# Sample memory-attention scores: per-head sums of six of the eight samples moved from VectorE to ScalarE, with the product buffers laid out anew

A Trainium2 kernel in raw Bass, reviewed for correctness before it was run.

## The reference

~~~python
import math
import jax, jax.numpy as jnp
from jax import lax
import numpy as np
D_MODEL = 1024
BATCH = 1
SEQ = 256
DEPTH = 1
DEC_BATCH = 8
DEC_SEQ = 1
PAST_LEN = 2048
PAGE_SIZE = 128
N_MEM = 256
CHUNK = 128
A_GROUPS = 4
A_GROUP_DIM = 128
A_WIDTH = A_GROUPS * A_GROUP_DIM
B_PAIRS = ((128, 1), (512, 4), (2048, 16))
B_HEADS_PER_GROUP = 4
B_HEADS = B_HEADS_PER_GROUP * len(B_PAIRS)
B_HEAD_DIM = 64
B_WIDTH = B_HEADS * B_HEAD_DIM
B_OUT = B_HEADS_PER_GROUP * B_HEAD_DIM
BAND_BLOCK = 128
C_HEADS = 4
C_HEAD_DIM = 128
C_WIDTH = C_HEADS * C_HEAD_DIM
N_BRANCH = 3
REL_BUCKETS = 32
REL_MAX_DIST = 2048
N_EXPERTS = 32
TOP_K = 4
D_FF = D_MODEL
SWIGLU_LIMIT = 7.0
SWIGLU_ALPHA = 1.702
MOE_BLOCK = 128
EPS = 1e-6
NEG_INF = -1e30
IN_SPLITS = (B_WIDTH, 2 * B_WIDTH, 3 * B_WIDTH, 3 * B_WIDTH + A_WIDTH, 3 * B_WIDTH + 2 * A_WIDTH, 3 * B_WIDTH + 2 * A_WIDTH + C_WIDTH)
IN_WIDTH = 3 * B_WIDTH + 2 * A_WIDTH + C_WIDTH + N_BRANCH * D_MODEL
kernel_name = 'hybrid_gmlp_dilated_moe_step'
def rmsnorm(x, g):
    xf = x.astype(jnp.float32)
    xf = xf * lax.rsqrt(jnp.mean(xf * xf, axis=-1, keepdims=True) + EPS)
    return (xf * g.astype(jnp.float32)).astype(x.dtype)
def layernorm(x, g, b):
    xf = x.astype(jnp.float32)
    xc = xf - jnp.mean(xf, axis=-1, keepdims=True)
    xf = xc * lax.rsqrt(jnp.mean(xc * xc, axis=-1, keepdims=True) + EPS)
    return (xf * g.astype(jnp.float32) + b.astype(jnp.float32)).astype(x.dtype)
def t5_bucket(dist):
    dist = np.maximum(np.asarray(dist), 0)
    max_exact = REL_BUCKETS // 2
    log_ratio = np.log(np.maximum(dist, max_exact) / max_exact) / math.log(REL_MAX_DIST / max_exact)
    large = np.minimum(max_exact + (log_ratio * (REL_BUCKETS - max_exact)).astype(np.int32), REL_BUCKETS - 1)
    return np.where(dist < max_exact, dist, large).astype(np.int32)
def chunk_spatial_gate(u, v, w_spatial, b_spatial):
    b, t, g, c = v.shape
    n_chunks = -(-t // CHUNK)
    vp = jnp.pad(v, ((0, 0), (0, n_chunks * CHUNK - t), (0, 0), (0, 0))).reshape(b, n_chunks, CHUNK, g, c)
    w_causal = jnp.where(np.tril(np.ones((CHUNK, CHUNK), bool)), w_spatial, 0.0)
    s = jnp.einsum('gij,bnjgc->bnigc', w_causal, vp) + b_spatial.T[:, :, None]
    return u * s.reshape(b, n_chunks * CHUNK, g, c)[:, :t]
def mixer_inputs(x, norm_mix, w_in, ln_v_g, ln_v_b, w_spatial, b_spatial):
    b, t, _ = x.shape
    h = rmsnorm(x, norm_mix)
    q_b, k_b, v_b, z_u, z_v, q_c, gate_logits = jnp.split(h @ w_in, IN_SPLITS, axis=-1)
    u = jax.nn.gelu(z_u).reshape(b, t, A_GROUPS, A_GROUP_DIM)
    v = layernorm(jax.nn.gelu(z_v), ln_v_g, ln_v_b).reshape(b, t, A_GROUPS, A_GROUP_DIM)
    a_out = chunk_spatial_gate(u, v, w_spatial, b_spatial).reshape(b, t, A_WIDTH)
    heads = (b, t, B_HEADS, B_HEAD_DIM)
    return (q_b.reshape(heads), k_b.reshape(heads), v_b.reshape(heads),
            q_c.reshape(b, t, C_HEADS, C_HEAD_DIM), gate_logits, a_out, v)
def dilated_band_attention(q, k, v, bias_table, window, dilation):
    b, s, h, hd = q.shape
    n = s // dilation
    reach = window // dilation
    blk = BAND_BLOCK
    nb = -(-n // blk)
    def subseq(t, front):
        t = t.reshape(b, n, dilation, h, hd).transpose(0, 2, 1, 3, 4)
        return jnp.pad(t, ((0, 0), (0, 0), (front, nb * blk - n), (0, 0), (0, 0)))
    def band(t):
        tb = subseq(t, blk).reshape(b, dilation, nb + 1, blk, h, hd)
        return jnp.concatenate([tb[:, :, :-1], tb[:, :, 1:]], axis=3)
    qb = subseq(q, 0).reshape(b, dilation, nb, blk, h, hd)
    kb, vb = band(k), band(v)
    steps = np.arange(blk)[:, None] + blk - np.arange(2 * blk)[None, :]
    key_idx = np.arange(nb)[:, None, None] * blk + np.arange(2 * blk)[None, None, :] - blk
    mask = ((steps >= 0) & (steps <= reach))[None] & (key_idx >= 0)
    bias = jnp.transpose(bias_table[t5_bucket(np.clip(steps, 0, reach) * dilation)], (2, 0, 1))
    logits = jnp.einsum('brnqhc,brnkhc->brnhqk', qb, kb).astype(jnp.float32) / math.sqrt(hd)
    logits = jnp.where(mask[:, None], logits + bias.astype(jnp.float32), NEG_INF)
    lse = jax.nn.logsumexp(logits, axis=-1)
    p = jnp.exp(logits - lse[..., None])
    out = jnp.einsum('brnhqk,brnkhc->brnqhc', p.astype(v.dtype), vb)
    out = out.reshape(b, dilation, nb * blk, h, hd)[:, :, :n].transpose(0, 2, 1, 3, 4).reshape(b, s, h, hd)
    lse = lse.transpose(0, 1, 2, 4, 3).reshape(b, dilation, nb * blk, h)[:, :, :n].transpose(0, 2, 1, 3).reshape(b, s, h)
    return out, lse
def dilated_cached_attention(q, kv_all, bias_table, window, dilation):
    b, t, h, hd = q.shape
    l = kv_all.shape[1] - t
    steps = np.arange(window // dilation + 1)
    idx = l + np.arange(t)[:, None] - steps[None, :] * dilation
    valid = idx >= 0
    kv = kv_all[:, np.maximum(idx, 0)]
    bias = bias_table[t5_bucket(steps * dilation)].T.astype(jnp.float32)
    logits = jnp.einsum('bthc,btjhc->bhtj', q, kv[:, :, :, 0]).astype(jnp.float32) / math.sqrt(hd)
    logits = jnp.where(valid[None, None], logits + bias[:, None, :], NEG_INF)
    lse = jax.nn.logsumexp(logits, axis=-1)
    p = jnp.exp(logits - lse[..., None])
    out = jnp.einsum('bhtj,btjhc->bthc', p.astype(q.dtype), kv[:, :, :, 1])
    return out, lse.transpose(0, 2, 1)
def combine_by_denominator(outs, lses):
    w = jax.nn.softmax(jnp.stack(lses), axis=0)
    o = jnp.einsum('gbth,gbthc->bthc', w.astype(outs[0].dtype), jnp.stack(outs))
    return o.reshape(o.shape[0], o.shape[1], B_OUT)
def memory_kv(mem, norm_mem, w_mem_kv):
    b, m, _ = mem.shape
    return (rmsnorm(mem, norm_mem) @ w_mem_kv).reshape(b, m, 2, C_HEADS, C_HEAD_DIM)
def memory_attention(q, mem_kv):
    b, t = q.shape[:2]
    logits = jnp.einsum('bthc,bmhc->bhtm', q, mem_kv[:, :, 0]).astype(jnp.float32) / math.sqrt(C_HEAD_DIM)
    p = jax.nn.softmax(logits, axis=-1)
    out = jnp.einsum('bhtm,bmhc->bthc', p.astype(q.dtype), mem_kv[:, :, 1])
    return out.reshape(b, t, C_WIDTH)
def merge_branches(x, a_out, b_out, c_out, gate_logits, w_branch_a, w_branch_b, w_branch_c, w_out):
    gates = jax.nn.sigmoid(gate_logits.reshape(*gate_logits.shape[:-1], N_BRANCH, D_MODEL))
    merged = (gates[..., 0, :] * (a_out @ w_branch_a) + gates[..., 1, :] * (b_out @ w_branch_b)
              + gates[..., 2, :] * (c_out @ w_branch_c))
    return x + merged @ w_out
def moe_swiglu(h, w_router, b_router, w_gate_up, b_gate_up, w_down, b_down):
    lead = h.shape[:-1]
    xt = h.reshape(-1, D_MODEL)
    n_tok = xt.shape[0]
    n_rows = n_tok * TOP_K
    logits = (xt @ w_router + b_router).astype(jnp.float32)
    top_vals, top_idx = lax.top_k(logits, TOP_K)
    gates = jax.nn.softmax(top_vals, axis=-1)
    flat_e = top_idx.reshape(-1)
    order = jnp.argsort(flat_e)
    sorted_e = flat_e[order]
    counts = jnp.bincount(flat_e, length=N_EXPERTS)
    padded = (counts + MOE_BLOCK - 1) // MOE_BLOCK * MOE_BLOCK
    start = jnp.cumsum(counts) - counts
    pend = jnp.cumsum(padded)
    dest = (pend - padded)[sorted_e] + jnp.arange(n_rows) - start[sorted_e]
    n_blocks = -(-(n_rows + N_EXPERTS * (MOE_BLOCK - 1)) // MOE_BLOCK)
    cap = n_blocks * MOE_BLOCK
    x_disp = jnp.zeros((cap, D_MODEL), xt.dtype).at[dest].set(xt[order // TOP_K])
    block_expert = jnp.clip(jnp.searchsorted(pend, jnp.arange(n_blocks) * MOE_BLOCK, side='right'), 0, N_EXPERTS - 1)
    def expert_block(args):
        xb, e = args
        gate, up = jnp.split(xb @ w_gate_up[e] + b_gate_up[e], 2, axis=-1)
        gate = jnp.minimum(gate, SWIGLU_LIMIT)
        up = jnp.clip(up, -SWIGLU_LIMIT, SWIGLU_LIMIT)
        act = gate * jax.nn.sigmoid(SWIGLU_ALPHA * gate) * (up + 1.0)
        return act @ w_down[e] + b_down[e]
    y_disp = lax.map(expert_block, (x_disp.reshape(n_blocks, MOE_BLOCK, D_MODEL), block_expert))
    y_sorted = y_disp.reshape(cap, D_MODEL)[dest]
    y_rows = jnp.zeros((n_rows, D_MODEL), y_sorted.dtype).at[order].set(y_sorted)
    y = jnp.einsum('nk,nkd->nd', gates.astype(y_rows.dtype), y_rows.reshape(n_tok, TOP_K, D_MODEL))
    return y.reshape(*lead, D_MODEL)
def channel_mixer(x, norm_ffn, w_router, b_router, w_gate_up, b_gate_up, w_down, b_down):
    return x + moe_swiglu(rmsnorm(x, norm_ffn), w_router, b_router, w_gate_up, b_gate_up, w_down, b_down)
def setup_inputs(seed: int = 0) -> dict:
    key = jax.random.key(seed)
    ks = iter(jax.random.split(key, 32))
    def nrm(shape, scale=1.0):
        return scale * jax.random.normal(next(ks), shape, jnp.float32)
    def gain(shape):
        return 1.0 + nrm(shape, 0.02)
    win_caches = [nrm((DEPTH, DEC_BATCH, min(w, PAST_LEN), 2, B_HEADS_PER_GROUP, B_HEAD_DIM)) for w, _ in B_PAIRS]
    return {
        'x_prompt': nrm((BATCH, SEQ, D_MODEL)),
        'x_sample': nrm((DEC_BATCH, DEC_SEQ, D_MODEL)),
        'cache_win0_kv': win_caches[0],
        'cache_win1_kv': win_caches[1],
        'cache_win2_kv': win_caches[2],
        'cache_mem_kv': nrm((DEPTH, DEC_BATCH, N_MEM, 2, C_HEADS, C_HEAD_DIM)),
        'mem_prompt': nrm((BATCH, N_MEM, D_MODEL)),
        'rel_bias': nrm((REL_BUCKETS, B_HEADS), 0.5),
        'norm_mix': gain((DEPTH, D_MODEL)),
        'norm_mem': gain((DEPTH, D_MODEL)),
        'w_in': nrm((DEPTH, D_MODEL, IN_WIDTH), D_MODEL ** -0.5),
        'ln_v_g': gain((DEPTH, A_WIDTH)),
        'ln_v_b': nrm((DEPTH, A_WIDTH), 0.02),
        'w_spatial': nrm((DEPTH, A_GROUPS, CHUNK, CHUNK), 0.5 * CHUNK ** -0.5),
        'b_spatial': 1.0 + nrm((DEPTH, A_GROUPS, CHUNK), 0.1),
        'w_mem_kv': nrm((DEPTH, D_MODEL, 2 * C_WIDTH), D_MODEL ** -0.5),
        'w_branch_a': nrm((DEPTH, A_WIDTH, D_MODEL), A_WIDTH ** -0.5),
        'w_branch_b': nrm((DEPTH, B_OUT, D_MODEL), B_OUT ** -0.5),
        'w_branch_c': nrm((DEPTH, C_WIDTH, D_MODEL), C_WIDTH ** -0.5),
        'w_out': nrm((DEPTH, D_MODEL, D_MODEL), D_MODEL ** -0.5),
        'norm_ffn': gain((DEPTH, D_MODEL)),
        'w_router': nrm((DEPTH, D_MODEL, N_EXPERTS), D_MODEL ** -0.5),
        'b_router': nrm((DEPTH, N_EXPERTS), 0.01),
        'w_gate_up': nrm((DEPTH, N_EXPERTS, D_MODEL, 2 * D_FF), D_MODEL ** -0.5),
        'b_gate_up': nrm((DEPTH, N_EXPERTS, 2 * D_FF), 0.02),
        'w_down': nrm((DEPTH, N_EXPERTS, D_FF, D_MODEL), D_FF ** -0.5),
        'b_down': nrm((DEPTH, N_EXPERTS, D_MODEL), 0.02),
        'norm_final': gain((D_MODEL,)),
    }
def reference(x_prompt, x_sample, cache_win0_kv, cache_win1_kv, cache_win2_kv, cache_mem_kv, mem_prompt,
              rel_bias, norm_mix, norm_mem, w_in, ln_v_g, ln_v_b, w_spatial, b_spatial, w_mem_kv,
              w_branch_a, w_branch_b, w_branch_c, w_out, norm_ffn, w_router, b_router,
              w_gate_up, b_gate_up, w_down, b_down, norm_final):
    caches = (cache_win0_kv, cache_win1_kv, cache_win2_kv)
    xp, xs = x_prompt, x_sample
    t_p = x_prompt.shape[1]
    win_p = [[] for _ in B_PAIRS]
    win_s = [[] for _ in B_PAIRS]
    mem_p, chunk_s = [], []
    for layer in range(DEPTH):
        mix_w = (norm_mix[layer], w_in[layer], ln_v_g[layer], ln_v_b[layer], w_spatial[layer], b_spatial[layer])
        merge_w = (w_branch_a[layer], w_branch_b[layer], w_branch_c[layer], w_out[layer])
        ffn_w = (norm_ffn[layer], w_router[layer], b_router[layer], w_gate_up[layer], b_gate_up[layer],
                 w_down[layer], b_down[layer])
        q_b, k_b, v_b, q_c, gate_logits, a_out, _ = mixer_inputs(xp, *mix_w)
        kv_b = jnp.stack([k_b, v_b], axis=2)
        outs, lses = [], []
        for g, (window, dilation) in enumerate(B_PAIRS):
            hs = slice(g * B_HEADS_PER_GROUP, (g + 1) * B_HEADS_PER_GROUP)
            o, l = dilated_band_attention(q_b[:, :, hs], k_b[:, :, hs], v_b[:, :, hs], rel_bias[:, hs], window, dilation)
            outs.append(o)
            lses.append(l)
            win_p[g].append(kv_b[:, t_p - min(window, t_p):, :, hs])
        mem_kv = memory_kv(mem_prompt, norm_mem[layer], w_mem_kv[layer])
        mem_p.append(mem_kv)
        xp = merge_branches(xp, a_out, combine_by_denominator(outs, lses), memory_attention(q_c, mem_kv),
                            gate_logits, *merge_w)
        xp = channel_mixer(xp, *ffn_w)
        q_b, k_b, v_b, q_c, gate_logits, a_out, v_rows = mixer_inputs(xs, *mix_w)
        kv_b = jnp.stack([k_b, v_b], axis=2)
        outs, lses = [], []
        for g, (window, dilation) in enumerate(B_PAIRS):
            hs = slice(g * B_HEADS_PER_GROUP, (g + 1) * B_HEADS_PER_GROUP)
            kv_all = jnp.concatenate([caches[g][layer], kv_b[:, :, :, hs]], axis=1)
            o, l = dilated_cached_attention(q_b[:, :, hs], kv_all, rel_bias[:, hs], window, dilation)
            outs.append(o)
            lses.append(l)
            n_all = kv_all.shape[1]
            win_s[g].append(kv_all[:, n_all - min(window, n_all):])
        chunk_s.append(v_rows)
        xs = merge_branches(xs, a_out, combine_by_denominator(outs, lses), memory_attention(q_c, cache_mem_kv[layer]),
                            gate_logits, *merge_w)
        xs = channel_mixer(xs, *ffn_w)
    y_prompt = rmsnorm(xp, norm_final)
    y_sample = rmsnorm(xs, norm_final)
    return (y_prompt, y_sample,
            jnp.stack(win_p[0]), jnp.stack(win_p[1]), jnp.stack(win_p[2]), jnp.stack(mem_p),
            jnp.stack(win_s[0]), jnp.stack(win_s[1]), jnp.stack(win_s[2]), jnp.stack(chunk_s))
_drawn_inputs = setup_inputs
def setup_inputs(seed=0):
    import zlib
    import numpy as np
    out = dict(_drawn_inputs(seed))
    spreads = {}
    factors = {'norm_mem': 2.837,
     'ln_v_b': 7.742,
     'b_gate_up': 5.429,
     'b_down': 6.248,
     'norm_final': 29.684,
     'ln_v_g': 7.247}
    for name, (base, spread) in spreads.items():
        noise = np.random.default_rng([zlib.crc32(name.encode()), seed]).standard_normal(out[name].shape)
        drawn = base * np.exp(spread * noise) if base else spread * noise
        out[name] = __import__('jax').numpy.asarray(drawn.astype(out[name].dtype))
    for name, factor in factors.items():
        out[name] = (out[name] * factor).astype(out[name].dtype)
    return out
~~~

## The kernel before

This version passed the check below.

Parts that the change does not touch are left out, as marked.

~~~python
import math
from contextlib import ExitStack
import concourse.bass as bass
import numpy as np
from concourse import mybir
F32 = mybir.dt.float32
BF16 = mybir.dt.bfloat16
I32 = mybir.dt.int32
U32 = mybir.dt.uint32
ALU = mybir.AluOpType
ACT = mybir.ActivationFunctionType
AX = mybir.AxisListType
P = 128
D = 1024
KD = D // P
SEQ = 256
NS = 8
NT = SEQ + NS
TILES = ((0, 128), (128, 128), (256, NS))
PAIRS = ((128, 1), (512, 4), (2048, 16))
NG = len(PAIRS)
HPG = 4
NH = NG * HPG
HD = 64
BW = NH * HD
REL_BUCKETS = 32
REL_MAX_DIST = 2048
AG = 4
NM = 256
CH = 4
CD = 128
E = 32
TOPK = 4
EPS = 1e-6
NEG = -1e30
LIMIT = 7.0
ALPHA = 1.702
C_SCALE = 1.0 / math.sqrt(CD)
B_SCALE = 1.0 / math.sqrt(HD)
SLOTS = 64
PASSES = -(-NT // SLOTS)
CHUNKS = KD + KD // 2
ROUND = 2
KEYS = 3
HALF = NS // 2
VALUE_ROUNDS = {7: 0, 11: 1, 15: 2, 17: 3}
USED = CHUNKS - 2
PAIRED = KD // 2
PARTS = 3
HANK = 384
QO, KO, VO, UO, ZO, CO, GO = 0, BW, 2 * BW, 3 * BW, 3 * BW + 512, 3 * BW + 1024, 3 * BW + 1536
def t5_bucket(dist):
    dist = np.maximum(np.asarray(dist), 0)
    exact = REL_BUCKETS // 2
    ratio = np.log(np.maximum(dist, exact) / exact) / math.log(REL_MAX_DIST / exact)
    large = np.minimum(exact + (ratio * (REL_BUCKETS - exact)).astype(np.int32), REL_BUCKETS - 1)
    return np.where(dist < exact, dist, large).astype(np.int32)
def shape_constants():
    c = np.zeros((P, 4 * P + 3 + E + NS), np.float32)
    c[:, 0:P] = np.eye(P)
    c[:, P:2 * P] = np.triu(np.ones((P, P)))
    c[:, 2 * P:3 * P] = np.triu(np.ones((P, P)), 1)
    c[:, 3 * P:4 * P] = np.eye(P)[::-1]
    c[:, 4 * P] = c[:, 4 * P + 1] = 1
    c[:NS, 4 * P + 2] = 1
# ... lines 66 to 93 left out
def schedule():
    s = [("vec",)] + [("memT", k) for k in range(KD)] + [("xn",)] + [("kc", h) for h in range(CH)] + [("xT", k) for k in range(KD)]
    s += [("vc", t) for t in range(2)] + [("kct", t) for t in range(2)]
    s += [("q", m) for m in range(6)] + [("rel", g) for g in range(NG)] + [("sbias",), ("wsp",)] + [("k", m) for m in range(6)]
# ... lines 98 to 102 left out
    for b in range(2, NS):
        s += {2: big[0:2], 3: big[2:4], 7: []}.get(b, big[b:b + 1]) + [("skc", b - 1), ("skb", b), ("sdot", b - 2)]
        if b == 5:
            s += [("norm_v",)]
    s += [("vat",), ("sp", 0), ("sp", 1), ("sp", 2), ("sp", 3), ("sdot", NS - 2), ("p", "a", 0), ("skc", NS - 1), ("sdot", NS - 1), ("g", "a", 0), ("slog",)]
    units = [("C", h, t) for t in range(2) for h in range(CH)] + [("B", h, t) for t in range(2) for h in range(HPG)]
    for n in range(len(units) + 2):
# ... lines 110 to 135 left out
ROTATING = {"vec", "wsp", "rel", "sbias", "memT", "kc", "xT", "vc", "kct", "q", "k", "v", "vs", "vsz", "kt", "qc", "qs", "qcs", "vts",
            "selfb", "zv", "zvs", "zvz", "zu", "vat", "sp", "p", "g", "ssum", "svb", "svc", "svbt", "svct", "wos", "wo", "woz", "xt", "rt", "lg", "pos"}
LAST_USE = {("kc", 3): 0, ("vc", 1): 1, ("q", 3): 2, ("k", 1): 3, ("k", 5): 4, ("v", 1, 0): 5, ("v", 1, 1): 6, ("qc", 3): 7,
# ... lines 139 to 145 left out
NORMED = {2: 0, 0: 1, 1: 2}
ROWS_DONE = {("wo", 0, 0): 1, ("woz", 0): 2, ("wo", 0, 1): 3, ("woz", 1): 4, ("wo", 1, 0): 5, ("wo", 1, 1): 6}
def build(nc, I, C, O):
# ... lines 149 to 154 left out
    with ExitStack() as ctx:
        def sb(name, shape, dt=F32):
            return ctx.enter_context(nc.sbuf_tensor(name, shape, dt))
        def sem(name):
            return ctx.enter_context(nc.semaphore(name))
        weights_at = sb("weights", [P, CHUNKS * 2048])
        scratch = weights_at[:, 0:4 * 2048]
        ring = weights_at[:, 4 * 2048:CHUNKS * 2048]
        def block_view(name, p=P):
            n = block_at[name] % 4
            k = blocks[block_at[name]][1].shape[1]
            c = blocks[block_at[name]][1].shape[2]
            return ring[0:p, n * 4096:n * 4096 + k * c].rearrange("p (k c) -> p k c", k=k)
        def chunk_slot(k):
            return k if k < 4 else 4 + (k - 2) % 8
        def chunk_view(k):
            n = chunk_slot(k)
            return weights_at[:, n * 2048:(n + 1) * 2048]
        kv_b = [scratch[:, n * 1792:n * 1792 + 768].rearrange("p (g c) -> p g c", g=NG) for n in range(2)]
        kv_c = [scratch[:, n * 1792 + 768:(n + 1) * 1792].rearrange("p (t c) -> p t c", t=2) for n in range(2)]
        mixed_s = scratch[0:3 * 32 + HPG, 6656:7424]
        probs = [scratch[:, 3584 + n * 768:3584 + (n + 1) * 768] for n in range(2)]
        probs_t = [scratch[:, 5120 + n * 768:5120 + (n + 1) * 768] for n in range(2)]
        mem_tok = scratch[:, 3584:3584 + 2048].rearrange("p (t c) -> p t c", t=2)
        prod = scratch[:, 6656:6656 + 1024]
        q_parts = scratch[0:PARTS * E, 3584:4224].bitcast(BF16)
        q_mid = scratch[0:NS, 4224:4864].bitcast(BF16)
        qs, slf = scratch[0:NS, 4864:6144], prod[0:NS, 0:BW]
        hT = sb("hT", [P, KD, NT])
        acc = hT
        merged = sb("merged", [P, KD, NT])
        memT = merged[:, :, 0:NM]
        x1 = sb("x1", [P, 3, D])
        hank = x1[:, :, :].rearrange("p t c -> p (t c)").rearrange("p (h k) -> p h k", h=NH)
        qk = sb("qk", [P, 12, NT])
        qT, kT = qk[:, 0:6, :], qk[:, 6:12, :]
        qcT = sb("qcT", [P, CH, NT])
        kvt = sb("kvt", [P, 2 * 3 * BW])
        k_tok = kvt[:, 0:3 * BW].rearrange("p (t c) -> p t c", t=3)
        v_tok = kvt[:, 3 * BW:6 * BW].rearrange("p (t c) -> p t c", t=3)
        kc = sb("kc", [P, CH * NM + 2 * 1024])
        kcT = kc[:, 0:CH * NM].rearrange("p (h m) -> p h m", h=CH)
        kvc = kc[:, CH * NM:].rearrange("p (t c) -> p t c", t=2)
        uT = sb("uT", [P, AG, NT])
        va = sb("va", [P, 3, 512])
        bT_all = sb("bT", [P, HPG * NT])
        bT = bT_all[:, 0:2 * NT].rearrange("p (j t) -> p j t", j=2)
        lnw = bT_all[:, 0:1024].rearrange("p (a c) -> p a c", a=2)
        sq = sb("sq", [P, 4 * P + 3 + E + NS])
# ... lines 204 to 220 left out
        sels = pair[0:REL_BUCKETS, 0:(NG + 1) * P].rearrange("p (g x) -> p g x", g=NG + 1)
        hrow = scratch[0:HPG, 6656:6656 + NG * HANK].rearrange("p (g x) -> p g x", g=NG)
        stat = sb("stat", [P, 40])
        bn = sb("bn", [P, 3, 6])
        bna = sb("bna", [P, 3, 2])
        flat = merged[:, :, :].rearrange("p k t -> p (k t)")
        kv_b.append(flat[:, 0:768].rearrange("p (g c) -> p g c", g=NG))
        kv_c.append(flat[:, 768:1792].rearrange("p (t c) -> p t c", t=2))
        sbias = sb("sbias", [P, 2 * NH])
        slog = sb("slog", [NS, NH])
        sdiag = sb("sdiag", [NS, NS, NH])
        samp = sb("samp", [P, NS * NH + NS * 2 * CH])
        sB, sC = samp[:, 0:NS * NH], samp[:, NS * NH:]
        smax = sb("smax", [P, NS * NH + NS * 2 * CH])
        stop = sb("stop", [P, NS * HPG + NS * CH])
        stot = sb("stot", [P, NS * HPG + NS * CH])
        sself = sb("sself", [P, NS * NH])
        vts = sb("vts", [P, NH // 2, NS])
# ... lines 239 to 283 left out
        psum = ctx.enter_context(nc.psum_tensor("psum", [P, 8 * 512], F32))
# ... lines 285 to 289 left out
        square_out = (wide[1], bT_all, wide[0])
        spread_b = [w[:, 0:BW] for w in wide]
        spread_c = bank[3]
        rel_rows = nc.dram_tensor("rel_rows", [NG, HPG, HANK], F32)
        s_sq, s_vecr, s_wsp, s_rel, s_sels, s_lnw, s_bsp, s_w00 = (sem("in_" + n) for n in (
            "square", "vectors", "wsp", "rel", "sample", "lnw", "bsp", "w00"))
        s_router_in, s_gfin_in, s_brow_in, s_grow_in = sem("in_router"), sem("in_gfin"), sem("in_brow"), sem("in_g_ffn_row")
        s_mem_in = [sem(f"in_mem{t}") for t in range(2)]
        s_x_in, s_xagain = sem("in_x"), sem("in_x_again")
        s_block_in = [sem(f"block_in{n}") for n in range(4)]
        s_chunk_in = [sem(f"chunk_in{n}") for n in range(CHUNKS)]
        s_used = sem("chunks_used")
        s_job = sem("job_done")
        s_taken = [sem(f"taken{n}") for n in range(3)]
        s_done = {n: sem("ready_" + n) for n in (
            "ones", "vec", "wspT", "rel_aug", "hrow", "sbias", "xn", "memn", "memT", "xT", "kcT", "kvc", "q", "k", "v", "ktok", "qc",
            "qs", "vts", "sdiag", "selfb", "sk", "va", "vraw", "uT", "aT", "sexp", "sprob", "parmax", "bs", "cs", "th", "merged",
            "masks", "posm", "bexp", "lgs")}
        s_hstore, s_hank, s_kv_in, s_kv_used, s_out = sem("hankel_stored"), sem("in_hankel"), sem("kv_in"), sem("kv_used"), sem("out")
        s_kvin = [sem(f"kv_in{n}") for n in range(KEYS)]
        s_qzero, s_qhi, s_qrest, s_qmid, s_qlow, s_qspread, s_qspreadc, s_qread = (
            sem("sample_q_" + n) for n in ("zeroed", "high", "rest", "mid", "low", "spread", "spread_c", "read"))
        s_valin = [sem(f"values_in{n}") for n in range(ROUND)]
        s_smix = sem("sample_mix")
        s_kvout, s_kvcout, s_vaout = sem("out_kv"), sem("out_memkv"), sem("out_chunk_v")
        s_copy = sem("out_shift")
        s_score, s_max, s_exp, s_prob, s_turned, s_pt, s_mixed, s_mixout = (sem("att_" + n) for n in (
            "scores", "max", "exp", "probs", "turned", "probs_t", "mixed", "out"))
        s_ss, s_ms, s_rt, s_rs = sem("sum_squares"), sem("mean_square"), sem("root"), sem("inv_root")
        s_tmax, s_texp = sem("top_shifted"), sem("top_exp")
        s_accout = sem("experts_summed")
        s_dve, s_act = sem("dve_step"), sem("act_step")
        s_p, s_pg, s_selb, s_gath, s_xf, s_gu, s_h, s_hturn, s_silu, s_actv, s_ytok, s_gturn, s_gT, s_scat, s_acc, s_y = (
            sem("moe_" + n) for n in ("select", "gated_select", "bias_select", "gathered", "x_rows", "gate_up", "h", "h_turned", "silu",
                                      "act", "y_tok", "g_turned", "gT", "scattered", "added", "y"))
        s_yzero, s_bdown = sem("y_tok_zeroed"), sem("in_b_down")
        s_bhi, s_bmid, s_bias, s_bres = (sem("bias_" + n) for n in ("high", "mid", "done", "rest"))
        s_xq, s_scale, s_xhi, s_xrest, s_xmid, s_xlo = (sem("rows_" + n) for n in ("gained", "scale", "high", "rest", "mid", "low"))
        s_acczero = sem("acc_zeroed")
        s_iota = sem("iota")
        s_finj, s_fin, s_finT = sem("final_turned"), sem("final_rows"), sem("final_added")
        def taken(eng, *s):
            eng.wait_ge(s_taken[job[s] % 3], job[s] // 3 + 1)
        block = ctx.enter_context(nc.Block())
        @block.sync
        def _(sp):
# ... lines 336 to 355 left out
            for n, (name, src) in enumerate(blocks):
# ... lines 357 to 361 left out
                if name == "gc1":
                    sp.wait_ge(s_mixed, 2 * (CH + HPG))
                    sp.dma_start(x1[:, 0:2, :], I["x_prompt"][0].rearrange("(t p) c -> p t c", p=P)).then_inc(s_xagain, 16)
                    sp.dma_start(x1[0:NS, 2, :], I["x_sample"][:, 0, :]).then_inc(s_xagain, 16)
# ... lines 366 to 390 left out
            for k in range(CHUNKS):
                if k < 4:
                    sp.wait_ge(s_mixed, 2 * (CH + HPG))
                    taken(sp, "svct", 1)
                else:
# ... lines 396 to 425 left out
        def _(pool):
# ... lines 427 to 454 left out
            def keys(b):
                if b >= KEYS:
                    pool.wait_ge(s_kv_used, b - KEYS + 1)
                stream(0, b, kv_b[b % KEYS], kv_c[b % KEYS], s_kvin[b % KEYS])
            def values(b):
# ... lines 460 to 501 left out
        def _(pe):
# ... lines 503 to 524 left out
            for s in steps:
# ... lines 526 to 603 left out
                elif kind == "skb":
# ... lines 605 to 608 left out
                    if b >= 2:
                        pe.wait_ge(s_qread, 2 * (b - 2) + 1)
                    spread = pick_b[:, b:b + 1].to_broadcast([PARTS * E, P])
                    mm(spread_b[b % 2][:, 0:512], spread, q_parts[:, 0:512])
                    mm(spread_b[b % 2][:, 512:BW], spread, q_parts[:, 512:BW]).then_inc(s_qspread, 1)
                elif kind == "skc":
                    b, = a
                    if b >= 1:
                        pe.wait_ge(s_qread, 2 * (b - 1) + 2)
                    mm(spread_c, pick_b[:, b:b + 1].to_broadcast([PARTS * E, P]), q_parts[:, BW:BW + 512]).then_inc(s_qspreadc, 1)
                elif kind == "vs":
                    n, = a
# ... lines 621 to 649 left out
                elif kind == "p":
# ... lines 651 to 654 left out
                    elif br_ == "c":
                        taken(pe, "svct", 1)
                        pe.wait_ge(s_mixout, 2 * (CH + HPG))
                        last = wide_tile(o[:, 0:NT], weights("wc"), m, qcT, CH)
                    else:
# ... lines 660 to 878 left out
        def _(dve):
            done = [0]
            def seq(ins):
                done[0] += 1
                ins.then_inc(s_dve, 1)
                dve.wait_ge(s_dve, done[0])
            def rms_scale(r, n, count):
                dve.wait_ge(s_ss, count)
                nc.vector.tensor_scalar(r, r, 1.0 / n, EPS, ALU.mult, ALU.add).then_inc(s_ms, 1)
            V = nc.vector
            V.memset(ones[:], 1.0).then_inc(s_done["ones"], 1)
# ... lines 890 to 894 left out
            for t in range(2):
                ins = V.tensor_scalar(mem_tok[:, t, :], mem_tok[:, t, :], stat[:, t:t + 1], None, ALU.mult)
                if t == 0:
                    seq(ins)
            ins.then_inc(s_done["memn"], 1)
            for s in steps:
                kind, a = s[0], s[1:]
# ... lines 902 to 913 left out
                elif kind == "wsp":
                    ready()
                    V.tensor_tensor(wspT[:], o.rearrange("p (g i) -> p g i", g=AG),
                                        triu.unsqueeze(1).to_broadcast([P, AG, P]), ALU.mult).then_inc(free, 1)
                    V.tensor_copy(pick_b[:], quarters[0:PARTS * E, 0:NS])
                elif kind == "sbias":
# ... lines 920 to 926 left out
                elif kind == "xn":
# ... lines 928 to 930 left out
                    for t, (_, tn) in enumerate(TILES):
                        ins = V.tensor_scalar(x1[0:tn, t, :], x1[0:tn, t, :], stat[0:tn, 2 + t:3 + t], None, ALU.mult)
                        if t < 2:
                            seq(ins)
                    ins.then_inc(s_done["xn"], 1)
                elif kind == "xT":
                    k, = a
# ... lines 938 to 950 left out
                elif kind in ("qs", "qcs"):
                    c, w = (a[0] * 384, 384) if kind == "qs" else (BW, 512)
                    ready()
                    V.tensor_copy(qs[:, c:c + w], o[0:NS, 0:w]).then_inc(free, 1)
                    own()
                    if kind == "qcs":
                        dve.wait_ge(s_hstore, 16)
                        seq(V.tensor_tensor(slf, qs[:, 0:BW], k_tok[0:NS, 2, :], ALU.mult))
                        seq(V.tensor_reduce(slog[:], slf.rearrange("p (h c) -> p h c", c=HD), AX.X, ALU.add))
                        seq(V.tensor_tensor(slog[:], slog[:], sbias[0:NS, NH:2 * NH], ALU.add))
                        V.tensor_tensor(sdiag[:], ident[0:NS, 0:NS].unsqueeze(2).to_broadcast([NS, NS, NH]),
                                        slog[:].unsqueeze(1).to_broadcast([NS, NS, NH]), ALU.mult).then_inc(s_done["sdiag"], 1)
                elif kind == "qrest":
                    dve.wait_ge(s_qhi, 1)
                    V.tensor_tensor(qs, qs, q_parts[0:NS, :], ALU.subtract).then_inc(s_qrest, 1)
                elif kind == "qlow":
                    dve.wait_ge(s_qmid, 1)
                    V.tensor_tensor(q_parts[2 * E:2 * E + NS, :], qs, q_mid, ALU.subtract).then_inc(s_qlow, 1)
                elif kind == "vts":
                    ready()
                    V.tensor_copy(vts[:], o[:, 0:NH // 2 * NS].rearrange("p (i b) -> p i b", i=NH // 2)).then_inc(free, 1)
                    own()
                elif kind == "selfb":
                    ready()
                    V.tensor_copy(sself[:], o[:, 0:NS * NH]).then_inc(free, 1)
                    own()
                elif kind == "sdot":
                    b, = a
                    dve.wait_ge(s_kvin[b % KEYS], 64 * (b // KEYS + 1))
                    dve.wait_ge(s_qspread, b + 1)
                    V.tensor_tensor(prod[:, 0:BW], kv_b[b % KEYS].rearrange("p g c -> p (g c)"), spread_b[b % 2], ALU.mult).then_inc(s_qread, 1)
                    dve.wait_ge(s_qread, 2 * b + 1)
                    seq(V.tensor_reduce(sB[:, b * NH:(b + 1) * NH], prod[:, 0:BW].rearrange("p (h c) -> p h c", c=HD), AX.X, ALU.add))
                    dve.wait_ge(s_qspreadc, b + 1)
                    V.tensor_tensor(prod.rearrange("p (t c) -> p t c", t=2), kv_c[b % KEYS], spread_c.unsqueeze(1).to_broadcast([P, 2, 512]),
                                    ALU.mult).then_inc(s_qread, 1)
                    dve.wait_ge(s_qread, 2 * b + 2)
                    dve.sem_inc(s_kv_used, 1)
                    seq(V.tensor_reduce(sC[:, b * 8:(b + 1) * 8], prod.rearrange("p (h c) -> p h c", c=CD), AX.X, ALU.add))
                elif kind == "norm_v":
                    taken(dve, "zv", 0)
                    taken(dve, "zv", 1)
                    taken(dve, "zvz")
                    for t, (_, tn) in enumerate(TILES):
                        seq(V.bn_stats(bn[0:tn, t, :], va[0:tn, t, :]))
                        seq(V.bn_aggr(bna[0:tn, t, :], bn[0:tn, t, :]))
                        seq(V.tensor_scalar(stat[0:tn, 8 + t:9 + t], bna[0:tn, t, 1:2], EPS, None, ALU.add))
                    dve.sem_inc(s_ms, 1)
                    dve.wait_ge(s_rt, 3)
                    seq(V.reciprocal(stat[:, 8:11], stat[:, 8:11]))
                    dve.wait_ge(s_lnw, 32)
                    for t, (_, tn) in enumerate(TILES):
                        v = va[0:tn, t, :]
                        seq(V.tensor_scalar(v, v, bna[0:tn, t, 0:1], stat[0:tn, 8 + t:9 + t], ALU.subtract, ALU.mult))
                        seq(V.tensor_tensor(v, v, lnw[0:tn, 0, :], ALU.mult))
                        seq(V.tensor_tensor(v, v, lnw[0:tn, 1, :], ALU.add))
                    dve.sem_inc(s_done["va"], 1)
                elif kind == "vat":
                    dve.wait_ge(s_bsp, 16)
                    dve.wait_ge(s_w00, 16)
                    taken(dve, "zu", AG - 1)
                    ready()
                    t3 = tmp[0][:, 0:AG * NS].rearrange("p (g b) -> p g b", g=AG)
                    V.tensor_tensor(t3, o[:, 0:AG * NS].rearrange("p (g b) -> p g b", g=AG),
                                        w00[:].unsqueeze(2).to_broadcast([P, AG, NS]), ALU.mult).then_inc(free, 1)
                    own()
                    seq(V.tensor_tensor(t3, t3, bsp[:, :, 0:1].to_broadcast([P, AG, NS]), ALU.add))
                    V.tensor_tensor(uT[:, :, SEQ:NT], uT[:, :, SEQ:NT], t3, ALU.mult).then_inc(s_done["aT"], 1)
                elif kind == "sp":
                    g, = a
                    ready()
                    t2 = tmp[1][:, 0:SEQ].rearrange("p (t i) -> p t i", t=2)
                    V.tensor_tensor(t2, o[:, 0:SEQ].rearrange("p (t i) -> p t i", t=2),
                                        bsp[:, g, :].unsqueeze(1).to_broadcast([P, 2, P]), ALU.add).then_inc(free, 1)
                    own()
                    seq(V.tensor_tensor(uT[:, g, 0:SEQ], uT[:, g, 0:SEQ], tmp[1][:, 0:SEQ], ALU.mult))
                    dve.sem_inc(s_done["aT"], 1)
                elif kind == "slog":
                    b3 = sB.rearrange("p (b h) -> p b h", b=NS)
                    seq(V.tensor_scalar(sC, sC, C_SCALE, None, ALU.mult))
                    seq(V.tensor_tensor(b3, b3, sbias[:, 0:NH].unsqueeze(1).to_broadcast([P, NS, NH]), ALU.add))
                    dve.sem_inc(s_done["lgs"], 1)
                elif kind == "stop":
                    dve.wait_ge(s_done["parmax"], 1)
                    mB = smax[:, 0:NS * NH]
                    seq(V.tensor_tensor(mB, mB, sself[:], ALU.max))
                    m4 = mB.rearrange("p (b g h) -> p b h g", b=NS, g=NG)
                    m5 = smax[:, NS * NH:].rearrange("p (b t h) -> p b h t", b=NS, t=2)
                    top3 = stop[:, 0:NS * HPG].rearrange("p (b h) -> p b h", b=NS)
                    top4 = stop[:, NS * HPG:].rearrange("p (b h) -> p b h", b=NS)
                    seq(V.tensor_reduce(top3, m4, AX.X, ALU.max))
                    seq(V.tensor_reduce(top4, m5, AX.X, ALU.max))
                    s4 = sB.rearrange("p (b g h) -> p b g h", b=NS, g=NG)
                    f4 = sself[:].rearrange("p (b g h) -> p b g h", b=NS, g=NG)
                    c4 = sC.rearrange("p (b t h) -> p b t h", b=NS, t=2)
                    seq(V.tensor_tensor(s4, s4, top3.unsqueeze(2).to_broadcast([P, NS, NG, HPG]), ALU.subtract))
                    seq(V.tensor_tensor(f4, f4, top3.unsqueeze(2).to_broadcast([P, NS, NG, HPG]), ALU.subtract))
                    seq(V.tensor_tensor(c4, c4, top4.unsqueeze(2).to_broadcast([P, NS, 2, CH]), ALU.subtract))
                    dve.sem_inc(s_done["lgs"], 1)
                elif kind == "ssum":
                    ready()
                    seq(V.tensor_tensor(smax[:, 0:NS * NH], o[:, 0:NS * NH], sself[:], ALU.add))
                    V.tensor_copy(smax[:, NS * NH:], o[:, NS * NH:NS * (NH + 2 * CH)]).then_inc(free, 1)
                    own()
                    t3 = stot[:, 0:NS * HPG].rearrange("p (b h) -> p b h", b=NS)
                    t4 = stot[:, NS * HPG:].rearrange("p (b h) -> p b h", b=NS)
                    seq(V.tensor_reduce(t3, smax[:, 0:NS * NH].rearrange("p (b g h) -> p b h g", b=NS, g=NG), AX.X, ALU.add))
                    seq(V.tensor_reduce(t4, smax[:, NS * NH:].rearrange("p (b t h) -> p b h t", b=NS, t=2), AX.X, ALU.add))
                    seq(V.reciprocal(stot[:], stot[:]))
                    s4 = sB.rearrange("p (b g h) -> p b g h", b=NS, g=NG)
                    f4 = sself[:].rearrange("p (b g h) -> p b g h", b=NS, g=NG)
                    c4 = sC.rearrange("p (b t h) -> p b t h", b=NS, t=2)
                    seq(V.tensor_tensor(s4, s4, t3.unsqueeze(2).to_broadcast([P, NS, NG, HPG]), ALU.mult))
                    seq(V.tensor_tensor(f4, f4, t3.unsqueeze(2).to_broadcast([P, NS, NG, HPG]), ALU.mult))
                    seq(V.tensor_tensor(c4, c4, t4.unsqueeze(2).to_broadcast([P, NS, 2, CH]), ALU.mult))
                    dve.sem_inc(s_done["sprob"], 1)
                    for half in range(2):
                        r = slice(half * HD, (half + 1) * HD)
                        pf = sself[r, :].rearrange("p (b i a) -> p a i b", b=NS, a=2)[:, half, :, :]
                        seq(V.tensor_tensor(vts[r, :, :], vts[r, :, :], pf, ALU.mult))
                    seq(V.tensor_reduce(vself[:], vts[:].rearrange("p (g j) b -> p j b g", g=NG), AX.X, ALU.add))
                elif kind in ("svbt", "svct"):
                    r, = a
                    ready()
                    at, to = n % 3 * 512, slice(SEQ + r * HALF, SEQ + (r + 1) * HALF)
                    if kind == "svbt":
                        for half in range(2):
                            hs = slice(half * HD, (half + 1) * HD)
                            picked = psum[hs, at + half:at + half + 2 * (P + 2)].rearrange("p (j x) -> p j x", j=2)[:, :, 0:32 * HALF:32]
                            ins = V.tensor_tensor(bT[hs, :, to], picked, vself[hs, :, r * HALF:(r + 1) * HALF], ALU.add)
                            if half == 0:
                                seq(ins)
                        ins.then_inc(free, 1)
                    else:
                        picked = psum[:, at:at + CH * (P + 1)].rearrange("p (h x) -> p h x", h=CH)[:, :, 0:32 * HALF:32]
                        V.tensor_copy(qcT[:, :, to], picked).then_inc(free, 1)
                elif kind == "score":
# ... lines 1088 to 1090 left out
                    if what == "C":
                        seq(V.tensor_reduce(m, wide[0][:, 0:NM], AX.X, ALU.max))
                        V.tensor_scalar(m, m, -C_SCALE, None, ALU.mult).then_inc(s_max, 1)
                    else:
# ... lines 1095 to 1115 left out
                elif kind == "g":
# ... lines 1117 to 1120 left out
                    taken(dve, *s)
                    V.scalar_tensor_tensor(tmp[i % 2], th[i % 2][:], 1.0, o[:, 0:NT], ALU.add, ALU.mult).then_inc(s_taken[n % 3], 1)
                    dve.wait_ge(s_taken[n % 3], n // 3 + 1)
                    if br_ == "a":
# ... lines 1125 to 1130 left out
                elif kind in ("wo", "woz"):
# ... lines 1132 to 1136 left out
                    ready()
                    V.tensor_tensor(x1[0:tn, t, cs], x1[0:tn, t, cs], o[0:tn, :], ALU.add).then_inc(free, 1)
                    own()
                    V.tensor_tensor(xr[0:tn, t, cs], x1[0:tn, t, cs], g_row[0:tn, cs], ALU.mult).then_inc(s_xq, 1)
# ... lines 1141 to 1147 left out
                elif kind == "scale":
# ... lines 1149 to 1151 left out
                    seq(V.tensor_tensor(stat[:, cs], stat[:, cs.start + 8:cs.stop + 8], stat[:, cs.start + 11:cs.stop + 11], ALU.add))
                    V.tensor_scalar(stat[:, cs], stat[:, cs], 1.0 / D, EPS, ALU.mult, ALU.add).then_inc(s_ms, 1)
                    dve.wait_ge(s_rt, 4 + g)
                    V.reciprocal(stat[:, cs], stat[:, cs]).then_inc(s_scale, 1)
# ... lines 1156 to 1184 left out
                elif kind == "lg":
# ... lines 1186 to 1188 left out
                    for t, (_, tn) in enumerate(TILES):
                        ins = V.scalar_tensor_tensor(lg[0:tn, t, :], o[0:tn, t * E:(t + 1) * E], stat[0:tn, 24 + NORMED[t]:25 + NORMED[t]],
                                                     br[0:tn, :], ALU.mult, ALU.add)
                        if t < 2:
                            seq(ins)
                    ins.then_inc(free, 1)
                    own()
                elif kind == "top":
# ... lines 1197 to 1218 left out
            def gate_weights():
# ... lines 1220 to 1227 left out
                seq(V.memset(sel_g, 0.0))
                V.tensor_copy(gate_slots[:, :, :, 0, :], gw.unsqueeze(2).to_broadcast([P, 3, 2, E])).then_inc(s_pg, 1)
            def select_p(b, e):
                first = iota[:, b * SLOTS:(b + 1) * SLOTS] if isinstance(b, int) else iota[:, bass.ds(b * SLOTS, SLOTS)]
# ... lines 1232 to 1234 left out
            def add_up(n33, j):
                dve.wait_ge(s_scat, n33 * PAIRED + (j + 1))
                for c, part in ((j, 0), (PAIRED + j, 1)):
                    V.tensor_tensor(acc[:, c, :], p_a[j % 2][part], acc[:, c, :], ALU.add).then_inc(s_acc, 1)
            def one_pass(b):
                select_p(b, 0)
# ... lines 1241 to 1247 left out
                with dve.Fori(0, E) as i:
# ... lines 1249 to 1252 left out
                    V.tensor_tensor(sel_g.rearrange("p t (a s) -> p t a s", a=2), sel_p.unsqueeze(2).to_broadcast([P, 3, 2, SLOTS]),
                                    gws[:, :, bass.ds(i, 1)].unsqueeze(3).to_broadcast([P, 3, 2, SLOTS]), ALU.mult).then_inc(s_pg, 1)
                    V.tensor_copy(sel_b[0:PARTS * E, 0:SLOTS],
                                  expert_row[:, bass.ds(i, 1)].to_broadcast([PARTS * E, SLOTS])).then_inc(s_selb, 1)
# ... lines 1257 to 1279 left out
            for t, (_, tn) in enumerate(TILES):
                dve.wait_ge(s_finj, t + 1)
                V.tensor_tensor(x1[0:tn, t, :], x1[0:tn, t, :], wide[t % 2][0:tn, :], ALU.add).then_inc(s_finT, 1)
            rms_scale(stat[:, 28:31], D, 14)
            dve.wait_ge(s_rt, 6)
# ... lines 1285 to 1290 left out
        def _(act):
            A = nc.scalar
            done = [0]
            def seq(ins):
                done[0] += 1
                ins.then_inc(s_act, 1)
                act.wait_ge(s_act, done[0])
            with nc.allow_non_contiguous_dma(reason="small vectors"):
# ... lines 1299 to 1301 left out
            def squares(dst, src, junk):
                A.activation(junk, src, ACT.Square, accum_out=dst).then_inc(s_ss, 1)
            junk = merged[:, :, :].rearrange("p a b -> p (a b)")
            act.wait_ge(s_dve, 1)
# ... lines 1306 to 1315 left out
            for s in steps:
# ... lines 1317 to 1351 left out
                    act.wait_ge(s_job, n + 1)
                    A.activation(va[0:tn, t, :], o[0:tn, :], ACT.Gelu_apprx_tanh).then_inc(free, 1)
                elif kind == "qcs":
                    for x in (("qs", 0), ("qs", 1), ("qcs",)):
                        taken(act, *x)
                    act.wait_ge(s_qzero, 1)
                    A.copy(q_parts[0:NS, :], qs).then_inc(s_qhi, 1)
                elif kind == "qrest":
                    act.wait_ge(s_qrest, 1)
                    A.copy(q_mid, qs).then_inc(s_qmid, 1)
                    A.copy(q_parts[E:E + NS, :], qs).then_inc(s_qmid, 1)
                elif kind in ("svb", "svc"):
                    c, w = (0, HPG * HD) if kind == "svb" else (HPG * HD, CH * CD)
                    act.wait_ge(s_job, n + 1)
                    if kind == "svb" and a[0] == 2:
                        taken(act, "svct", 0)
                    at = slice(64 * (a[0] % 2), 64 * (a[0] % 2) + 32 * (ROUND - 1) + HPG)
                    A.copy(mixed_s[at, c:c + w], o[at, 0:w]).then_inc(free, 1)
                    if a[0] % 2 == 1:
                        act.wait_ge(free, n // 3 + 1)
                        act.sem_inc(s_smix, 1)
                elif kind == "zu":
                    act.wait_ge(s_job, n + 1)
                    A.activation(uT[:, a[0], :], o[:, 0:NT], ACT.Gelu_apprx_tanh).then_inc(free, 1)
                elif kind == "norm_v":
                    act.wait_ge(s_ms, 3)
                    A.activation(stat[:, 8:11], stat[:, 8:11], ACT.Sqrt).then_inc(s_rt, 1)
                elif kind == "stop":
                    act.wait_ge(s_done["lgs"], 2)
                    A.activation(samp[:], samp[:], ACT.Exp).then_inc(s_done["sexp"], 1)
                    A.activation(sself[:], sself[:], ACT.Exp).then_inc(s_done["sexp"], 1)
                elif kind == "score":
                    n2, (what, h, t) = a
                    act.wait_ge(s_max, n2 + 1)
                    m, r = stat[:, 16 + n2 % 2:17 + n2 % 2], stat[:, 18 + n2 % 2:19 + n2 % 2]
                    if n2 >= 2:
                        act.wait_ge(s_turned, n2 - 1)
                    if what == "C":
                        A.activation(probs[n2 % 2][:, 0:NM], wide[0][:, 0:NM], ACT.Exp, bias=m, scale=C_SCALE,
                                     accum_out=r).then_inc(s_exp, 1)
                    else:
                        nk = (t + 1) * P
                        A.activation(probs[n2 % 2].rearrange("p (g k) -> p g k", g=NG)[:, :, 0:nk],
                                     wide[0][:, 0:768].rearrange("p (g k) -> p g k", g=NG)[:, :, 0:nk], ACT.Exp, bias=m,
                                     accum_out=r).then_inc(s_exp, 1)
                elif kind == "turn":
                    n2, (what, h, t) = a
# ... lines 1399 to 1495 left out
_INS = ["x_prompt", "x_sample", "cache_win0_kv", "cache_win1_kv", "cache_win2_kv", "cache_mem_kv", "mem_prompt", "rel_bias", "norm_mix",
        "norm_mem", "w_in", "ln_v_g", "ln_v_b", "w_spatial", "b_spatial", "w_mem_kv", "w_branch_a", "w_branch_b", "w_branch_c", "w_out",
        "norm_ffn", "w_router", "b_router", "w_gate_up", "b_gate_up", "w_down", "b_down", "norm_final"]
_OUTS = [(1, SEQ, D), (NS, 1, D), (1, 1, 128, 2, HPG, HD), (1, 1, 256, 2, HPG, HD), (1, 1, 256, 2, HPG, HD), (1, 1, NM, 2, CH, CD),
         (1, NS, 128, 2, HPG, HD), (1, NS, 512, 2, HPG, HD), (1, NS, 2048, 2, HPG, HD), (1, NS, 1, AG, 128)]
def kernel(**inputs):
# ... lines 1502 to 1505 left out
    for name in _INS:
        a = np.ascontiguousarray(inputs[name])
        arrays[f"in_{name}"] = a
        ins[name] = nc.dram_tensor(f"in_{name}", a.shape, mybir.dt.from_np(a.dtype), kind="ExternalInput").ap()
    for name, a in shape_constants().items():
        arrays[f"const_{name}"] = a
        consts[name] = nc.dram_tensor(f"const_{name}", a.shape, F32, kind="ExternalInput").ap()
    outs = [nc.dram_tensor(f"out_{i}", shape, F32, kind="ExternalOutput").ap() for i, shape in enumerate(_OUTS)]
# ... lines 1514 to 1517 left out
~~~

## The change

The per-head sums of the cached-memory scores took a 1024-wide VectorE reduction for every sample. For the first six samples, ScalarE now takes them as eight Copy activations with `accum_out`, one per 128-wide head. VectorE can move on to the next sample's products meanwhile. The window products get their own buffer `prod_b`, the memory products alternate between two buffers `prod_c`, and the semaphore `s_csum` hands each buffer back.

~~~diff
--- before.py
+++ after.py
@@ -40,8 +40,9 @@
 SLOTS = 64
 PASSES = -(-NT // SLOTS)
 CHUNKS = KD + KD // 2
 ROUND = 2
+BY_ACT = 6
 KEYS = 3
 HALF = NS // 2
 VALUE_ROUNDS = {7: 0, 11: 1, 15: 2, 17: 3}
 USED = CHUNKS - 2
@@ -178,8 +179,10 @@
         mem_tok = scratch[:, 3584:3584 + 2048].rearrange("p (t c) -> p t c", t=2)
         prod = scratch[:, 6656:6656 + 1024]
         q_parts = scratch[0:PARTS * E, 3584:4224].bitcast(BF16)
         q_mid = scratch[0:NS, 4224:4864].bitcast(BF16)
+        prod_b = scratch[:, 6144:6144 + BW]
+        prod_c = [scratch[:, a:a + 1024] for a in (4864, 7168)]
         qs, slf = scratch[0:NS, 4864:6144], prod[0:NS, 0:BW]
         hT = sb("hT", [P, KD, NT])
         acc = hT
         merged = sb("merged", [P, KD, NT])
@@ -310,8 +313,9 @@
         s_qzero, s_qhi, s_qrest, s_qmid, s_qlow, s_qspread, s_qspreadc, s_qread = (
             sem("sample_q_" + n) for n in ("zeroed", "high", "rest", "mid", "low", "spread", "spread_c", "read"))
         s_valin = [sem(f"values_in{n}") for n in range(ROUND)]
         s_smix = sem("sample_mix")
+        s_csum = sem("memory_scores_summed")
         s_kvout, s_kvcout, s_vaout = sem("out_kv"), sem("out_memkv"), sem("out_chunk_v")
         s_copy = sem("out_shift")
         s_score, s_max, s_exp, s_prob, s_turned, s_pt, s_mixed, s_mixout = (sem("att_" + n) for n in (
             "scores", "max", "exp", "probs", "turned", "probs_t", "mixed", "out"))
@@ -977,17 +981,20 @@
                 elif kind == "sdot":
                     b, = a
                     dve.wait_ge(s_kvin[b % KEYS], 64 * (b // KEYS + 1))
                     dve.wait_ge(s_qspread, b + 1)
-                    V.tensor_tensor(prod[:, 0:BW], kv_b[b % KEYS].rearrange("p g c -> p (g c)"), spread_b[b % 2], ALU.mult).then_inc(s_qread, 1)
+                    V.tensor_tensor(prod_b, kv_b[b % KEYS].rearrange("p g c -> p (g c)"), spread_b[b % 2], ALU.mult).then_inc(s_qread, 1)
                     dve.wait_ge(s_qread, 2 * b + 1)
-                    seq(V.tensor_reduce(sB[:, b * NH:(b + 1) * NH], prod[:, 0:BW].rearrange("p (h c) -> p h c", c=HD), AX.X, ALU.add))
+                    seq(V.tensor_reduce(sB[:, b * NH:(b + 1) * NH], prod_b.rearrange("p (h c) -> p h c", c=HD), AX.X, ALU.add))
                     dve.wait_ge(s_qspreadc, b + 1)
-                    V.tensor_tensor(prod.rearrange("p (t c) -> p t c", t=2), kv_c[b % KEYS], spread_c.unsqueeze(1).to_broadcast([P, 2, 512]),
+                    if b >= 2:
+                        dve.wait_ge(s_csum, min(b - 1, BY_ACT))
+                    V.tensor_tensor(prod_c[b % 2].rearrange("p (t c) -> p t c", t=2), kv_c[b % KEYS], spread_c.unsqueeze(1).to_broadcast([P, 2, 512]),
                                     ALU.mult).then_inc(s_qread, 1)
                     dve.wait_ge(s_qread, 2 * b + 2)
                     dve.sem_inc(s_kv_used, 1)
-                    seq(V.tensor_reduce(sC[:, b * 8:(b + 1) * 8], prod.rearrange("p (h c) -> p h c", c=CD), AX.X, ALU.add))
+                    if b >= BY_ACT:
+                        seq(V.tensor_reduce(sC[:, b * 8:(b + 1) * 8], prod_c[b % 2].rearrange("p (h c) -> p h c", c=CD), AX.X, ALU.add))
                 elif kind == "norm_v":
                     taken(dve, "zv", 0)
                     taken(dve, "zv", 1)
                     taken(dve, "zvz")
@@ -1026,8 +1033,9 @@
                     seq(V.tensor_tensor(uT[:, g, 0:SEQ], uT[:, g, 0:SEQ], tmp[1][:, 0:SEQ], ALU.mult))
                     dve.sem_inc(s_done["aT"], 1)
                 elif kind == "slog":
                     b3 = sB.rearrange("p (b h) -> p b h", b=NS)
+                    dve.wait_ge(s_csum, BY_ACT)
                     seq(V.tensor_scalar(sC, sC, C_SCALE, None, ALU.mult))
                     seq(V.tensor_tensor(b3, b3, sbias[:, 0:NH].unsqueeze(1).to_broadcast([P, NS, NH]), ALU.add))
                     dve.sem_inc(s_done["lgs"], 1)
                 elif kind == "stop":
@@ -1369,8 +1377,16 @@
                     A.copy(mixed_s[at, c:c + w], o[at, 0:w]).then_inc(free, 1)
                     if a[0] % 2 == 1:
                         act.wait_ge(free, n // 3 + 1)
                         act.sem_inc(s_smix, 1)
+                elif kind == "sdot":
+                    b, = a
+                    if b < BY_ACT:
+                        act.wait_ge(s_qread, 2 * b + 2)
+                        for i in range(2 * CH):
+                            head = prod_c[b % 2][:, i * CD:(i + 1) * CD]
+                            ins = A.activation(head, head, ACT.Copy, accum_out=sC[:, b * 2 * CH + i:b * 2 * CH + i + 1])
+                        ins.then_inc(s_csum, 1)
                 elif kind == "zu":
                     act.wait_ge(s_job, n + 1)
                     A.activation(uT[:, a[0], :], o[:, 0:NT], ACT.Gelu_apprx_tanh).then_inc(free, 1)
                 elif kind == "norm_v":
~~~

## The check

The check is the build for the chip, then a run in the instruction-level simulator with its race detector on. The run must end, and the outputs must be finite and agree with the reference within bounds. The ways it can end:

A. it passes
B. a data race: two accesses to the same memory (SBUF, PSUM or DRAM) that nothing orders, a PSUM bank conflict among them
C. a semaphore race: a wait that different increments can meet, or an increment or clear that is not ordered with a wait and can change what the wait sees
D. deadlock or hang: instructions wait on each other for ever, whether the build finds the cycle, the simulator stops, or the run times out
E. NaN or inf turns up in an output or on the way
F. wrong values: finite, but they differ from the reference by more than the check allows
G. a read of memory that was never written or still holds another tile's data, or an access out of bounds
H. the build refuses the kernel: no space, an operand or instruction that the hardware rules do not allow, or a check of the builder such as low-precision accumulation
I. the chip stops the program with an error

## The review, before the run

**Layout of `scratch` (8192 columns).** The new views are `prod_c[0]` 4864:5888, `prod_b` 6144:6912 and `prod_c[1]` 7168:8192. They are disjoint from one another. They are also clear of kv buffers 0 and 1 (0:3584), `q_parts` (3584:4224) and `q_mid` (4224:4864); kv buffer 2 lies in `merged`. They do alias older and later tenants, which follow.

**`prod_c[0]` over `qs` (rows 0–7, 4864:6144).** The last readers of `qs` are the two ScalarE copies in `qrest` and VectorE's `qlow` subtract. `qlow` waits only for `s_qmid` 1, so it does not cover the second copy, `A.copy(q_parts[E:E + NS, :], qs)`. However, that copy writes `q_parts`, which the PE reads in `skb`. `sdot` 0 writes only after `dve.wait_ge(s_qspread, b + 1)`. The PE's waits are left out, but the earlier version needed all of `q_parts` finished before that matmul. That orders both reads of `qs` before the overwrite.

**`hrow` and `slf` (from 6656).** `qcs` waits `s_hstore` 16 before writing `slf`, and every use of `slf` goes through `seq`. `mem_tok` (to 5632) was consumed by transposes that VectorE or ScalarE evacuated much earlier.

**Later tenants.**
- `probs[1]`, `probs_t[0]` and `probs_t[1]` now overlap `prod_c[0]` and `prod_b`. The first writes follow `s_max`, which VectorE raises after `slog`. By then every VectorE reduction has been waited for and `s_csum` is 6.
- `mixed_s` follows `sprob`.
- The weight chunks wait for `s_mixed` 16 and `svct` 1.

**`s_csum` counts.**
- ScalarE increments once for each of b = 0..5, six in all.
- VectorE waits for 1, 2, 3, 4, 5, 6 at b = 2..7. Reusing buffer b%2 needs sample b−2 done, which is count b−1, so every value is exact.
- `slog` waits for 6 before scaling `sC`. Samples 6 and 7 are reduced on VectorE through `seq`.

**`s_qread`.** VectorE still increments twice per sample. ScalarE waits for 2b+2, which only the memory product of sample b can reach. `kv_used` is still raised after that product has finished reading `kv_c`. The PE's waits for 2(b−2)+1 and 2(b−1)+2 still mean the same.

**One increment for eight activations.** Only the last Copy carries `then_inc(s_csum, 1)`. The heads and the `sC` columns are disjoint, so no wait is needed between the eight. Release of heads 0–6 relies on ScalarE completing in order; the Trainium skill's "PSUM — Partial Sum Buffer" page calls the ScalarE and VectorE queues strict FIFO. The passing version already relies on this: `V.tensor_copy(pick_b[:], ...)` has no increment at all, yet the PE reads `pick_b`. The author's habit elsewhere of `seq` on the earlier instructions of a group makes this the place that deserves the least trust.

**Deadlock.** ScalarE at `sdot` b waits for VectorE's `sdot` b. That needs `skb` b and `skc` b, which stand earlier in the schedule, and keys released by older `sdot`s. VectorE at b waits for ScalarE's b−2, also earlier. PE `skc` b−1 waits for `sdot` b−2, which needs no later PE step. No cycle appears, even with ScalarE now held between its evictions.

**Indices and numerics.** Head i covers columns i·128 to (i+1)·128 and lands in `sC` column b·8+i. This matches the old `(h c)` reduction over t·4+h. Each product buffer is fully written before it is read. The sum of 128 stays in fp32. `accum_out` overwrites, as its reuse for the exp row sums shows.

**Builder rules.** Copy is already used through `A.activation`, and `accum_out` with Square and Exp. Their combination does not appear in the code shown, a small risk. The new total is roughly 150 named semaphores, under the 256 on the core, of which some are reserved. No new SBUF is allocated.

**Residual.** A hidden view of columns 7680:8192 would be clobbered, but every scratch view shown stops at 7808 or earlier.

Chances: A 87%, B 5%, C 1%, D 2%, E 0.5%, F 1.5%, G 0.5%, H 2%, I 0.5%.

Forecast: A

## The result

The version produced NaN or inf.

~~~text
NonfiniteError: psum has 1568 nan elements, 17.01388888888889%
~~~

## The repair

A later version passed the same check. Against the failing version:

~~~diff
--- before.py
+++ after.py
@@ -167,19 +167,19 @@
             c = blocks[block_at[name]][1].shape[2]
             return ring[0:p, n * 4096:n * 4096 + k * c].rearrange("p (k c) -> p k c", k=k)
         def chunk_slot(k):
             return k if k < 4 else 4 + (k - 2) % 8
         def chunk_view(k):
             n = chunk_slot(k)
             return weights_at[:, n * 2048:(n + 1) * 2048]
         kv_b = [scratch[:, n * 1792:n * 1792 + 768].rearrange("p (g c) -> p g c", g=NG) for n in range(2)]
         kv_c = [scratch[:, n * 1792 + 768:(n + 1) * 1792].rearrange("p (t c) -> p t c", t=2) for n in range(2)]
-        mixed_s = scratch[0:3 * 32 + HPG, 6656:7424]
+        mixed_s = scratch[0:3 * 32 + HPG, 7168:7936]
         probs = [scratch[:, 3584 + n * 768:3584 + (n + 1) * 768] for n in range(2)]
         probs_t = [scratch[:, 5120 + n * 768:5120 + (n + 1) * 768] for n in range(2)]
         mem_tok = scratch[:, 3584:3584 + 2048].rearrange("p (t c) -> p t c", t=2)
         prod = scratch[:, 6656:6656 + 1024]
         q_parts = scratch[0:PARTS * E, 3584:4224].bitcast(BF16)
         q_mid = scratch[0:NS, 4224:4864].bitcast(BF16)
         prod_b = scratch[:, 6144:6144 + BW]
         prod_c = [scratch[:, a:a + 1024] for a in (4864, 7168)]
         qs, slf = scratch[0:NS, 4864:6144], prod[0:NS, 0:BW]
~~~

## Why

**The fault.** The change split the single buffer `prod = scratch[:, 6656:6656 + 1024]` into `prod_b` (6144:6912) and `prod_c` (4864:5888 and 7168:8192). `mixed_s` stayed at `scratch[0:3 * 32 + HPG, 6656:7424]`. Before the change, the products had filled all 128 partitions of 6656:7680, so every byte of `mixed_s` held a finite number. Afterwards columns 6912:7168 lie in no product buffer.

**Why ScalarE does not fill them.** `mixed_s` has 100 rows. `at = slice(64 * (a[0] % 2), 64 * (a[0] % 2) + 32 * (ROUND - 1) + HPG)` gives rows 0:36 or 64:100, so rows 36 to 63 are never written by the copies. No other write shown reaches them in columns 6912:7168. `slf` covers 8 rows there, `hrow` covers 4, `mem_tok` ends at 5632 and `probs_t` at 6656. In the simulator those bytes are NaN.

**How they reach PSUM.** Columns 6912:7168 are local columns 256:512 of `mixed_s`, that is heads 0 and 1 of the `svc` half. `svct` 0 reads `mixed_s` turned. Rows 36 to 63 become columns 36 to 63 of each head's block, so columns 36:64 and 164:192 of that PSUM slot hold NaN. VectorE's strided `picked` reads none of them.

**How the message arises.** A later `svb` job gets a PSUM slot holding those leftovers. Its copy `A.copy(mixed_s[at, c:c + w], o[at, 0:w])` reads 36 rows by 256 columns, which is 9216 elements. Only heads' rows are meaningful, four at the start of each 32, so the 28 rows between still hold old contents. NaN in 28 rows by 56 columns is 1568, and 1568 / 9216 is 17.0139%, exactly the figures of the tool. An `svc` copy is 36 by 512 and would give another percentage. `svct` 0 must come first, so the job is `svb` 2 or `svb` 3.

**The repair.** Its one changed line moves `mixed_s` to 7168:7936. That lies wholly inside `prod_c[1]` (7168:8192), which VectorE writes on all 128 partitions for every odd sample. The rows between are again finite leftovers, and the NaN is gone at its source. The unused rows are still turned, and those inside `at` still copied, as in the version that first passed. The repair restores the old reliance on leftovers and does not stop the extra reads.

**No part in it.** `BY_ACT`, `s_csum`, the ScalarE `sdot` branch with its eight Copy activations, and the `slog` wait stand unchanged in the version that passes.

**Not settled.** The lines of `schedule()` that place `svct` and `svb` are left out, so which of the two rounds met the NaN, and which PSUM slot it was, cannot be counted. That the turn moves NaN without spreading it is inferred from the count: a plain sum against an identity would have filled all the turned columns of those two heads' blocks. By the printed picks, the bad elements would not have reached an output; this was not run.

## On a chip

Probably only the checker objects: the printed `picked` slices read column 32·s plus the head, never the columns made from the unwritten rows, so leftover bytes there would be carried along and dropped. This rests on the code, and on the simulator's turn not spreading NaN; whether the chip's turn treats a NaN bit pattern the same way is not shown.

## The review in hindsight

The review dismissed the buffer in one line: "`mixed_s` follows `sprob`." That settles who may write it and when. It assumed that the rows which nobody writes hold something harmless. The residual check, "A hidden view of columns 7680:8192 would be clobbered", looked only for columns newly covered and not for columns newly left bare.

Two printed facts would have shown it. Taking the new views off the old `prod` range 6656:7680 leaves 6912:7168 without any product, in the middle of `mixed_s` at 6656:7424. The printed `at` slice writes rows 0:36 and 64:100 of a 100-row view, so in the version before, rows 36 to 63 relied on the old products. Together they give a 28-row by 256-column hole.

"Each product buffer is fully written before it is read" was true, but was asked only of the new buffers, not of the later view that had been living on their leftovers. The findings on `s_csum`, `s_qread` and the order of the single increment stand as far as the check goes: those lines passed unchanged after the repair.

## What to carry to other kernels

When a scratch buffer is moved or split, list the columns it used to fill and no longer does, and find every later view over them. For each such view compare the rows and columns written with those read: a copy or transpose over a span with gaps also reads the gaps, and may have been clean only because an earlier tenant wrote them. Stale gap rows can travel through PSUM and be reported at a later job that reuses the slot. Factor the tool's counts into rows and columns, here 36 × 256 and 28 × 56, to find the instruction and the gap.
